# A change to a kernel

A Trainium2 kernel in Tile for eight cores. Each change is traced through the code before it is run; then its result is given, and at the end why.

## The inputs

From the reference program:

~~~python
D_MODEL = 1024
BATCH = 1
SEQ = 512
DEPTH = 1
SSM_WIDTH = 512
SSM_GROUP = 16
SSM_GROUPS = SSM_WIDTH // SSM_GROUP
SSM_STATE = 64
DT_MIN = 0.001
DT_MAX = 0.1
N_HEADS = 8
N_KV_HEADS = 2
HEAD_DIM = 64
Q_PER_KV = N_HEADS // N_KV_HEADS
ATTN_WIDTH = N_HEADS * HEAD_DIM
KV_WIDTH = N_KV_HEADS * HEAD_DIM
WINDOW = 128
BLOCK = 128
SPLITS = (SSM_WIDTH,
          SSM_WIDTH + ATTN_WIDTH,
          SSM_WIDTH + ATTN_WIDTH + KV_WIDTH,
          SSM_WIDTH + ATTN_WIDTH + 2 * KV_WIDTH,
          SSM_WIDTH + ATTN_WIDTH + 2 * KV_WIDTH + D_MODEL)
IN_COLS = SSM_WIDTH + ATTN_WIDTH + 2 * KV_WIDTH + 2 * D_MODEL
N_GROUPS = 4
EXPERTS_PER_GROUP = 4
N_EXPERTS = N_GROUPS * EXPERTS_PER_GROUP
TOP_K = 2
D_EXPERT = 256
EPS = 1e-6
NEG = -1e30
kernel_name = "hybrid_s5_swa_sink_hmoe"
~~~

The reference program's inputs, by name, type and shape, before any split over the cores:

~~~text
x: bfloat16 [1, 512, 1024]
norm_mix: bfloat16 [1, 1024]
w_in: bfloat16 [1, 1024, 3328]
ssm_lam_re: bfloat16 [1, 32, 64]
ssm_lam_im: bfloat16 [1, 32, 64]
ssm_log_dt: bfloat16 [1, 32]
ssm_b_re: bfloat16 [1, 32, 64, 16]
ssm_b_im: bfloat16 [1, 32, 64, 16]
ssm_c_re: bfloat16 [1, 32, 16, 64]
ssm_c_im: bfloat16 [1, 32, 16, 64]
ssm_d: bfloat16 [1, 512]
w_ssm_glu_val: bfloat16 [1, 512, 1024]
w_ssm_glu_gate: bfloat16 [1, 512, 1024]
q_norm: bfloat16 [1, 64]
k_norm: bfloat16 [1, 64]
attn_sinks: bfloat16 [1, 8]
w_attn_up: bfloat16 [1, 512, 1024]
w_out: bfloat16 [1, 1024, 1024]
norm_ffn: bfloat16 [1, 1024]
w_coarse: bfloat16 [1, 1024, 4]
w_fine: bfloat16 [1, 1024, 16]
w_expert_up: bfloat16 [1, 16, 1024, 512]
w_expert_down: bfloat16 [1, 16, 256, 1024]
~~~

## The kernel

This version passes the check below. Parts that the changes do not touch are left out, as marked.

~~~python
import numpy as np
import ml_dtypes
import concourse.bass as bass
from concourse import mybir
F32 = mybir.dt.float32
BF = mybir.dt.bfloat16
ACT = mybir.ActivationFunctionType
ALU = mybir.AluOpType
AX = mybir.AxisListType
ALL = [list(range(8))]
EIGHT = ("core_a", "core_b", "hbm")
EPS = 1e-6
TWO_PI = 6.283185
MAGIC = 12582912.0
def input_shard_spec():
    return {
        "ssm_lam_re": (None, EIGHT, None),
        "ssm_lam_im": (None, EIGHT, None),
        "ssm_log_dt": (None, EIGHT),
        "ssm_b_re": (None, EIGHT, None, None),
        "ssm_b_im": (None, EIGHT, None, None),
        "ssm_c_re": (None, EIGHT, None, None),
# ... lines 23 to 57 left out
def kernel(tc, ins, outs):
    nc = tc.nc
    out = outs[0]
    V, S, G, T, SY = nc.vector, nc.scalar, nc.gpsimd, nc.tensor, nc.sync
# ... lines 62 to 70 left out
    ) as PS:
        def mm(name="mm"):
            return PS.tile([128, 512], F32, name=name, tag="mm", bufs=2)
        def sm(name="sm", dt=F32):
            return PS.tile([128, 512 if dt == F32 else 1024], dt, name=name, tag="sm", bufs=3)
        def gt_(name):
            return PS.tile([128, 512], F32, name=name, tag="gt", bufs=1)
        def yy(name):
            return PS.tile([128, 2, 512], F32, name=name, tag="yy", bufs=1)
        win = ins["w_in"][0].rearrange("(k p) c -> p k c", p=128)
        xt = P.tile([128, 4, 1024], BF, name="xt", tag="xt_pk")
        xr = ins["x"][0].rearrange("(b p) d -> p b d", p=128)
        w1 = P.tile([128, 8, 256], BF, name="w1", tag="w1")
        cst = P.tile([128, 256], F32, name="cst")
        cb = P.tile([128, 512], BF, name="cb")
        nat = P.tile([12, 128], BF, name="nat")
        nat2 = P.tile([10, 128], BF, name="nat2")
        ldt = P.tile([2, 2], BF, name="ldt")
        bri = P.tile([128, 2, 2, 16], BF, name="bri")
        cn = P.tile([32, 2, 128], BF, name="cn")
        dd = P.tile([16, 4], BF, name="dd")
        sinkb = P.tile([128, 1], BF, name="sinkb")
        zsel = P.tile([64, 4, 240], BF, name="zsel")
        S.dma_start(out=cb[:], in_=cbdram[:])
        SY.dma_start(out=xt[:, 0, :], in_=xr[:, 0, :])
        S.dma_start(out=nat[0:8, :], in_=ins["norm_mix"][0].rearrange("(k p) -> k p", p=128))
        for i, n in enumerate(("ssm_lam_re", "ssm_lam_im")):
            S.dma_start(out=nat[8 + 2 * i : 10 + 2 * i, :], in_=ins[n][0].rearrange("(j g) s -> j (g s)", j=2))
        S.dma_start(out=cst[:], in_=cdram[:])
        for i, n in enumerate(("ssm_b_re", "ssm_b_im")):
            S.dma_start(out=bri[:, i], in_=ins[n][0].rearrange("(j g) s h -> (g s) j h", j=2))
        G.dma_start(out=ldt[:], in_=ins["ssm_log_dt"][0].rearrange("(j g) -> g j", j=2))
        for i, n in enumerate(("ssm_c_re", "ssm_c_im")):
            for j in range(2):
                G.dma_start(
                    out=cn[16 * j : 16 * j + 16, i, :].rearrange("h (g s) -> h g s", g=2),
                    in_=ins[n][0, 2 * j : 2 * j + 2].rearrange("g h s -> h g s"),
                )
        V.memset(nat2[:], 0.0)
        offs = (pid * 64 + 512, (pid // 4) * 64 + 1024, (pid // 4) * 64 + 1152, pid * 64)
        for i, o in enumerate(offs):
            SY.dma_start(out=w1[:, :, 64 * i : 64 * i + 64], in_=win[:, :, bass.ds(o, 64)])
        for b in range(1, 4):
            SY.dma_start(out=xt[:, b, :], in_=xr[:, b, :])
        SY.dma_start(out=nat2[0:8, :], in_=ins["norm_ffn"][0].rearrange("(k p) -> k p", p=128))
        SY.dma_start(out=nat2[8:9, 0:64], in_=ins["q_norm"][:, :])
        SY.dma_start(out=nat2[9:10, 0:64], in_=ins["k_norm"][:, :])
        SY.dma_start(out=sinkb[:], in_=ins["attn_sinks"][0:1, 0:1].to_broadcast([128, 1]))
        SY.dma_start(out=dd[:], in_=ins["ssm_d"][0].rearrange("(g h) -> h g", h=16))
        bias = P.tile([128, 256], BF, name="bias")
        gsel = P.tile([64, 3, 128], BF, name="gsel")
        SY.dma_start(out=bias[:], in_=bdram[bass.ds(pid, 1)].rearrange("o p n -> (o p) n"))
        SY.dma_start(out=zsel[:], in_=zdram[:])
        SY.dma_start(out=gsel[:], in_=gdram[bass.ds(pid, 1)].rearrange("o p i n -> (o p) i n"))
        wgs = [P.tile([128, 8, 1024], BF, name=f"wg{i}", tag=f"wg{i}") for i in range(2)]
        for h in range(4):
            SY.dma_start(
                out=wgs[h // 2][:, :, 512 * (h % 2) : 512 * (h % 2) + 512], in_=win[:, :, 1280 + 512 * h : 1792 + 512 * h]
            )
        wz = [P.tile([128, 4, 1024], BF, name=f"wz{i}", tag=f"wz{i}") for i in range(3)]
        for i, n in ((2, "w_attn_up"), (1, "w_ssm_glu_gate"), (0, "w_ssm_glu_val")):
            for r in range(8):
                SY.dma_start(
                    out=wz[i][16 * r : 16 * r + 16],
                    in_=ins[n][0, 64 * r : 64 * r + 64].rearrange("(g h) d -> h g d", h=16),
                )
        wo = P.tile([128, 8, 1024], BF, name="wo")
        for h in range(2):
            SY.dma_start(
                out=wo[:, 4 * h : 4 * h + 4], in_=ins["w_out"][0, 512 * h : 512 * h + 512].rearrange("(k p) d -> p k d", p=128)
            )
        wrb = P.tile([128, 8, 20], BF, name="wrb")
        SY.dma_start(out=wrb[:, :, 0:4], in_=ins["w_coarse"][0].rearrange("(k p) c -> p k c", p=128))
        SY.dma_start(out=wrb[:, :, 4:20], in_=ins["w_fine"][0].rearrange("(k p) c -> p k c", p=128))
        identf = cst[:, 0:128]
        mask8 = cst[:, 128:136]
        csel = cst[:, 136:152]
        tau = cst[:, 152:169]
        cgrid = cst[:, 169:233]
        mhalf = cst[:, 233:249]
        identb = cb[:, 0:128]
        m8e = cb[:, 128:256]
        selq = cb[0:2, 256:384]
        onesb = cb[:, 384:512]
        kz = P.tile([16, 4, 2, 240], BF, name="kz")
        G.memset(kz[:], 0.0)
        pe = [P.tile([128, 2, 256], F32, name=f"pe{i}", tag=f"pe{i}") for i in range(2)]
        G.memset(pe[0][:, 0, 0:128], 0.0)
        ET = mybir.EngineType
        order = tc.manual_schedule(engines={ET.PE, ET.Activation, ET.DVE})
        order.__enter__()
        pn = sm("pn", BF)
        T.transpose(pn[:, 0:12], nat[:], identb[0:12, 0:12])
        prm = P.tile([128, 12], F32, name="prm")
        V.tensor_copy(prm[:], pn[:, 0:12])
        gmix = prm[:, 0:8]
        lamf = prm[:, 8:12].rearrange("p (i j) -> p i j", i=2)
        pdt = mm("pdt")
        T.matmul(pdt[:, 0:2], selq, ldt[:], start=True, stop=True)
        dt = P.tile([128, 2], F32, name="dt")
        S.activation(dt[:], pdt[:, 0:2], ACT.Exp)
        ldv = P.tile([128, 2, 2], F32, name="ldv")
        V.tensor_tensor(ldv[:], lamf, dt[:].unsqueeze(1).to_broadcast([128, 2, 2]), op=ALU.mult)
        vt = P.tile([128, 2], F32, name="vt")
        V.tensor_scalar(vt[:], ldv[:, 1, :], 1.0 / (2 * np.pi), None, op0=ALU.mult)
        mag = P.tile([128, 2, 17], F32, name="mag")
        for j in range(2):
            S.activation(mag[:, j, :], tau, ACT.Exp, scale=ldv[:, 0, j : j + 1])
        v8 = P.tile([128, 2], F32, name="v8")
        v8r = P.tile([128, 2], F32, name="v8r")
        V.tensor_scalar(v8[:], vt[:], 8.0, None, op0=ALU.mult)
        V.tensor_scalar(v8r[:], v8[:], MAGIC, MAGIC, op0=ALU.add, op1=ALU.subtract)
        V.tensor_tensor(v8[:], v8[:], v8r[:], op=ALU.subtract)
        NP = 81
        ph = P.tile([128, 2, 2, NP], F32, name="ph")
        phr = P.tile([128, 2, 2, NP], F32, name="phr")
        sc = P.tile([128, 2, 2, NP], F32, name="sc")
        for j in range(2):
            V.tensor_scalar(ph[:, 0, j, 0:17], tau, vt[:, j : j + 1], None, op0=ALU.mult)
            V.tensor_scalar(ph[:, 0, j, 17:81], cgrid, v8[:, j : j + 1], None, op0=ALU.mult)
        V.tensor_scalar(ph[:, 1], ph[:, 0], 0.25, None, op0=ALU.add)
        V.tensor_scalar(phr[:], ph[:], MAGIC, MAGIC, op0=ALU.add, op1=ALU.subtract)
        V.tensor_tensor(ph[:], ph[:], phr[:], op=ALU.subtract)
        S.activation(sc[:], ph[:], ACT.Sin, scale=TWO_PI)
        xT = P.tile([128, 8, 512], BF, name="xT", tag="xT_e4")
        w1h = P.tile([128, 8, 256], BF, name="w1h", tag="w1h")
        w1l = P.tile([128, 8, 256], BF, name="w1l")
        ssx = P.tile([128, 4], F32, name="ssx")
        junk = P.tile([128, 1024], BF, name="junk")
        def xtr(b):
            bs = slice(128 * b, 128 * b + 128)
            pt = sm("pt", BF)
            for k in range(8):
                T.transpose(pt[:, 128 * k : 128 * k + 128], xt[:, b, 128 * k : 128 * k + 128], identb)
            dst, src = xT[:, :, bs], pt[:].rearrange("p (k n) -> p k n", k=8)
            if b % 2:
                V.tensor_copy(dst, src)
            else:
                S.copy(dst, src)
        def wsplit(ks):
            for k in ks:
                S.activation(w1h[:, k, :], w1[:, k, :], ACT.Copy, scale=gmix[:, k : k + 1])
                V.scalar_tensor_tensor(
                    w1l[:, k, :], w1[:, k, :], gmix[:, k : k + 1], w1h[:, k, :], op0=ALU.mult, op1=ALU.subtract
                )
        def xsq(b):
            S.activation(junk[:], xt[:, b, :], ACT.Square, accum_out=ssx[:, b : b + 1])
        pjt = yy("pj")
        pj = [pjt[:, h] for h in range(2)]
        def proj(b):
            bs = slice(128 * b, 128 * b + 128)
            n = 0
            for w in (w1h, w1l):
                for k in range(8):
                    T.matmul(
                        pj[b // 2][:, 256 * (b % 2) : 256 * (b % 2) + 192],
                        xT[:, k, bs],
                        w[:, k, 0:192],
                        start=(n == 0),
                        stop=(n == 15),
                    )
                    n += 1
        xtr(0)
        pn2 = sm("pn2", BF)
        for i in range(2):
            T.transpose(pn2[:, 32 * i : 32 * i + 32], cn[:, i, :], identb[0:32, 0:32])
        cf = P.tile([128, 2, 2, 16], F32, name="cf")
        nci_t = P.tile([128, 2, 16], F32, name="nci")
        V.tensor_copy(cf[:].rearrange("p a b c -> p (a b c)"), pn2[:, 0:64])
        V.tensor_scalar(nci_t[:], cf[:, 1], -1.0, None, op0=ALU.mult)
        wsplit(range(4))
        lb = P.tile([128, 2, 2, 17], F32, name="lb")
        V.tensor_tensor(lb[:, 0], sc[:, 1, :, 0:17], mag[:], op=ALU.mult)
        V.tensor_tensor(lb[:, 1], sc[:, 0, :, 0:17], mag[:], op=ALU.mult)
        xtr(1)
        wsplit(range(4, 8))
        xtr(2)
        xtr(3)
        proj(0)
        proj(1)
        pn3 = sm("pn3", BF)
        T.transpose(pn3[:, 0:10], nat2[:], identb[0:10, 0:10])
        for b in range(4):
            xsq(b)
        prm2 = P.tile([128, 10], F32, name="prm2")
        V.tensor_copy(prm2[:], pn3[:, 0:10])
        g2 = prm2[:, 0:8]
        sink = P.tile([128, 1], F32, name="sink")
        gq = P.tile([64, 1], F32, name="gq")
        V.tensor_copy(sink[:], sinkb[:])
        V.tensor_scalar(gq[:], prm2[0:64, 8:9], prm2[0:64, 9:10], 0.125, op0=ALU.mult, op1=ALU.mult)
        lr, li = lamf[:, 0, :], lamf[:, 1, :]
        t2 = P.tile([128, 10, 2], F32, name="t2")
        den, nr, bwr, bwi = t2[:, 7], t2[:, 0], t2[:, 8], t2[:, 9]
        V.tensor_scalar(nr, lb[:, 0, :, 1], -1.0, None, op0=ALU.add)
        ni = lb[:, 1, :, 1]
        V.tensor_tensor(t2[:, 1], lr, lr, op=ALU.mult)
        V.tensor_tensor(t2[:, 2], li, li, op=ALU.mult)
        V.tensor_tensor(den, t2[:, 1], t2[:, 2], op=ALU.add)
        V.reciprocal(den, den)
        V.tensor_tensor(t2[:, 1], nr, lr, op=ALU.mult)
        V.tensor_tensor(t2[:, 2], ni, li, op=ALU.mult)
        V.tensor_tensor(t2[:, 3], t2[:, 1], t2[:, 2], op=ALU.add)
        V.tensor_tensor(t2[:, 4], ni, lr, op=ALU.mult)
        V.tensor_tensor(t2[:, 5], nr, li, op=ALU.mult)
        V.tensor_tensor(t2[:, 6], t2[:, 4], t2[:, 5], op=ALU.subtract)
        V.tensor_tensor(bwr, t2[:, 3], den, op=ALU.mult)
        V.tensor_tensor(bwi, t2[:, 6], den, op=ALU.mult)
        lw = P.tile([128, 2, 2, 8], F32, name="lw")
        la = P.tile([128, 2, 2, 8], F32, name="la")
# ... lines 281 to 284 left out
        V.tensor_tensor(la[:, 0], lie, wi_b, op=ALU.mult)
        V.tensor_tensor(lw[:, 0], lw[:, 0], la[:, 0], op=ALU.subtract)
        V.tensor_tensor(lw[:, 1], lre, wi_b, op=ALU.mult)
        V.tensor_tensor(la[:, 1], lie, wr_b, op=ALU.mult)
        V.tensor_tensor(lw[:, 1], lw[:, 1], la[:, 1], op=ALU.add)
        brif = P.tile([128, 2, 2, 16], F32, name="brif")
        G.tensor_copy(brif[:], bri[:])
        qc = P.tile([128, 2, 2, 9, 16], F32, name="qc")
        qct = P.tile([128, 2, 9, 16], F32, name="qct")
        R9 = [128, 2, 9, 16]
        ar = lb[:, 0, :, 0:9].unsqueeze(3).to_broadcast(R9)
        ai = lb[:, 1, :, 0:9].unsqueeze(3).to_broadcast(R9)
        cr = cf[:, 0].unsqueeze(2).to_broadcast(R9)
        ci = cf[:, 1].unsqueeze(2).to_broadcast(R9)
        nci = nci_t[:].unsqueeze(2).to_broadcast(R9)
        G.tensor_tensor(qc[:, 0], ar, cr, op=ALU.mult)
        G.tensor_tensor(qct[:], ai, ci, op=ALU.mult)
        G.tensor_tensor(qc[:, 0], qc[:, 0], qct[:], op=ALU.subtract)
        G.tensor_tensor(qct[:], ai, cr, op=ALU.mult)
        G.tensor_tensor(qc[:, 1], ar, nci, op=ALU.mult)
        G.tensor_tensor(qc[:, 1], qc[:, 1], qct[:], op=ALU.subtract)
        pb = P.tile([128, 2, 2, 8, 16], F32, name="pb")
        pbt = P.tile([128, 2, 8, 16], F32, name="pbt")
        R8 = [128, 2, 8, 16]
        lwr = lw[:, 0].unsqueeze(3).to_broadcast(R8)
        lwi = lw[:, 1].unsqueeze(3).to_broadcast(R8)
        br = brif[:, 0].unsqueeze(2).to_broadcast(R8)
        bi = brif[:, 1].unsqueeze(2).to_broadcast(R8)
        def prep_pb():
            V.tensor_tensor(pb[:, 0], lwr, br, op=ALU.mult)
            V.tensor_tensor(pbt[:], lwi, bi, op=ALU.mult)
            V.tensor_tensor(pb[:, 0], pb[:, 0], pbt[:], op=ALU.subtract)
            V.tensor_tensor(pb[:, 1], lwr, bi, op=ALU.mult)
            V.tensor_tensor(pbt[:], lwi, br, op=ALU.mult)
            V.tensor_tensor(pb[:, 1], pb[:, 1], pbt[:], op=ALU.add)
        qch = P.tile([128, 2, 2, 9, 16], BF, name="qch")
        qcl = P.tile([128, 2, 2, 9, 16], BF, name="qcl")
        pbh7 = P.tile([128, 2, 2, 16], BF, name="pbh7")
        pbl7 = P.tile([128, 2, 2, 16], BF, name="pbl7")
        def prep_hl():
            S.copy(qch[:], qc[:])
            G.tensor_tensor(qcl[:], qc[:], qch[:], op=ALU.subtract)
            V.tensor_copy(pbh7[:], pb[:, :, :, 7, :])
            V.tensor_tensor(pbl7[:], pb[:, :, :, 7, :], pbh7[:], op=ALU.subtract)
        msx = P.tile([128, 4], F32, name="msx")
        epm = P.tile([128, 4], F32, name="epm")
        rx = P.tile([128, 4], F32, name="rx")
        V.tensor_scalar(msx[:], ssx[:], 1.0 / 1024, EPS, op0=ALU.mult, op1=ALU.add)
        V.tensor_scalar(epm[:], msx[:], EPS, None, op0=ALU.mult)
        G.tensor_tensor(rx[:], msx[:], mhalf[:, 0:4], op=ALU.pow)
        mt = P.tile([128, 4, 2, 128], BF, name="mt")
        kzf = P.tile([16, 4, 128], F32, name="kzf")
        ddf = P.tile([16, 4], F32, name="ddf")
        G.tensor_copy(ddf[:], dd[:])
        def prep_k():
            kp = [gt_("kp0"), mm("kp1")]
            for j in range(2):
                for q in range(2):
                    hp = slice(64 * q, 64 * q + 64)
                    n = 0
                    for i in range(2):
                        for a, c in ((pbh7, qch), (pbh7, qcl), (pbl7, qch)):
                            T.matmul(
                                kp[q][0:16, 128 * j : 128 * j + 128],
                                a[hp, i, j, :],
                                c[hp, i, j, 0:8, :].rearrange("p a b -> p (a b)"),
                                start=(n == 0),
                                stop=(n == 5),
                            )
                            n += 1
            kq = kzf[:].rearrange("p (j q) n -> p q j n", q=2)
            for q in range(2):
                S.copy(kq[:, q], kp[q][0:16, 0:256].rearrange("p (j n) -> p j n", j=2))
            for g in range(4):
                V.scalar_tensor_tensor(
                    kzf[:, g, 0:16], identf[0:16, 0:16], ddf[:, g : g + 1], kzf[:, g, 0:16], op0=ALU.mult, op1=ALU.add
                )
            S.copy(kz[:, :, 0, 112:240], kzf[:])
            G.tensor_tensor(kz[:, :, 1, 112:240], kzf[:], kz[:, :, 0, 112:240], op=ALU.subtract)
            for t in range(8):
                G.dma_start(out=mt[16 * t : 16 * t + 16], in_=kz[:, :, :, 112 - 16 * t : 240 - 16 * t])
        pbTh = P.tile([128, 4, 128], BF, name="pbTh")
        pbTl = P.tile([128, 4, 128], BF, name="pbTl")
        def prep_pbT():
            pp = sm("pp")
            for i in range(2):
                for j in range(2):
                    c0 = 128 * (2 * i + j)
                    T.transpose(pp[:, c0 : c0 + 128], pb[:, i, j].rearrange("p a b -> p (a b)"), identf)
            ppv = pp[:].rearrange("p (a n) -> p a n", a=4)
            S.copy(pbTh[:], ppv)
            V.tensor_tensor(pbTl[:], ppv, pbTh[:], op=ALU.subtract)
        decay = P.tile([128, 2, 2, 64], F32, name="decay")
        def prep_decay():
            for i in range(2):
                G.tensor_copy(decay[:, i], mag[:, :, 8:9].to_broadcast([128, 2, 64]))
            G.memset(decay[:, :, :, 0:1], 0.0)
        crr = P.tile([128, 4, 16], F32, name="crr")
        crh = P.tile([128, 4, 16], BF, name="crh")
        crl = P.tile([128, 4, 16], BF, name="crl")
        r128 = P.tile([128, 64], F32, name="r128")
        rown = P.tile([128, 64], F32, name="rown")
        mown = P.tile([128, 128], BF, name="mown")
        def prep_r():
            V.tensor_tensor(
                crr[:],
                csel.unsqueeze(1).to_broadcast([128, 4, 16]),
                rx[:].unsqueeze(2).to_broadcast([128, 4, 16]),
                op=ALU.mult,
            )
            V.tensor_copy(crh[:], crr[:])
            V.tensor_tensor(crl[:], crr[:], crh[:], op=ALU.subtract)
            G.tensor_copy(mown[:], mask8[:, bass.ds(pid, 1)].to_broadcast([128, 128]))
            pr = sm("pr")
            for c0, m in ((0, m8e), (64, mown[:])):
                for b in range(4):
                    o = pr[:, c0 + 16 * b : c0 + 16 * b + 16]
                    T.matmul(o, m, crh[:, b, :], start=True, stop=False)
                    T.matmul(o, m, crl[:, b, :], start=False, stop=True)
            V.tensor_copy(r128[:], pr[:, 0:64])
            V.tensor_copy(rown[:], pr[:, 64:128])
        qT = P.tile([64, 512], F32, name="qT")
        kT = P.tile([64, 512], F32, name="kT")
        vv = P.tile([128, 4, 64], F32, name="vv")
        ysend = P.tile([64, 8, 2, 64], BF, name="ysend")
        H = [dict() for _ in range(2)]
        def at_stats(h):
            d = H[h]
            p3 = pj[h].rearrange("p (b n) -> p b n", b=2)
            d["p3"] = p3
            sq = W.tile([128, 2, 128], F32, name="sq")
            S.activation(sq[:], p3[:, :, 0:128], ACT.Square)
            ss = P.tile([128, 2, 2], F32, name=f"ss{h}")
            V.tensor_reduce(
                ss[:].rearrange("p b i -> p (b i)"),
                sq[:].rearrange("p b (i n) -> p (b i) n", i=2),
                axis=AX.X,
                op=ALU.add,
            )
            V.scalar_tensor_tensor(
                ss[:],
                ss[:],
                1.0 / 64,
                epm[:, 2 * h : 2 * h + 2].unsqueeze(2).to_broadcast([128, 2, 2]),
                op0=ALU.mult,
                op1=ALU.add,
            )
            rs = P.tile([128, 2, 2], F32, name=f"rs{h}")
            G.tensor_tensor(
                rs[:].rearrange("p b i -> p (b i)"), ss[:].rearrange("p b i -> p (b i)"), mhalf[:, 0:4], op=ALU.pow
            )
            d["rs"] = rs
        def at_qk(h):
            d = H[h]
            rs, p3 = d["rs"], d["p3"]
            qk = W.tile([128, 2, 2, 64], F32, name="qk")
            V.tensor_tensor(
                qk[:],
                p3[:, :, 0:128].rearrange("p b (i n) -> p b i n", i=2),
                rs[:].unsqueeze(3).to_broadcast([128, 2, 2, 64]),
                op=ALU.mult,
            )
            pq = sm("pq")
            for j in range(2):
                T.transpose(pq[:, 128 * j : 128 * j + 128], qk[:, j].rearrange("p i n -> p (i n)"), identf)
            hs = slice(256 * h, 256 * h + 256)
            S.activation(qT[:, hs], pq[0:64, 0:256], ACT.Copy, scale=gq[:])
            V.tensor_copy(kT[:, hs], pq[64:128, 0:256])
        def at_score(h):
            d = H[h]
            s2 = sm("s2")
            for j in range(2):
                b = 2 * h + j
                lo = 0 if b else 128
                o = s2[:, 256 * j + lo : 256 * j + 256]
                T.matmul(o, identb, bias[:, lo:256], start=True, stop=False)
                T.matmul(o, qT[:, 128 * b : 128 * b + 128], kT[:, 128 * b - 128 + lo : 128 * b + 128], start=False, stop=True)
            d["s2"] = s2
        def at_soft(h):
            d = H[h]
            s2 = d["s2"]
            rxb = rx[:, 2 * h : 2 * h + 2].unsqueeze(2)
            V.tensor_tensor(
                vv[:, 2 * h : 2 * h + 2, :], d["p3"][:, :, 128:192], rxb.to_broadcast([128, 2, 64]), op=ALU.mult
            )
            mx = P.tile([128, 5, 2], F32, name=f"mx{h}")
            if h:
                V.tensor_reduce(mx[:, 0], s2[:].rearrange("p (b n) -> p b n", b=2), axis=AX.X, op=ALU.max)
            else:
                V.tensor_reduce(mx[:, 0, 0:1], s2[:, 128:256], axis=AX.X, op=ALU.max)
                V.tensor_reduce(mx[:, 0, 1:2], s2[:, 256:512], axis=AX.X, op=ALU.max)
            V.tensor_scalar(mx[:, 1], mx[:, 0], sink[:], -1.0, op0=ALU.max, op1=ALU.mult)
            for j in range(2):
                lo = 0 if 2 * h + j else 128
                S.activation(
                    pe[h][:, j, lo:256],
                    s2[:, 256 * j + lo : 256 * j + 256],
                    ACT.Exp,
                    bias=mx[:, 1, j : j + 1],
                    accum_out=mx[:, 2, j : j + 1],
                )
            S.activation(mx[:, 3], mx[:, 1], ACT.Exp, bias=sink[:])
            V.tensor_tensor(mx[:, 2], mx[:, 2], mx[:, 3], op=ALU.add)
            V.reciprocal(mx[:, 4], mx[:, 2])
            V.tensor_tensor(pe[h][:], pe[h][:], mx[:, 4].unsqueeze(2).to_broadcast([128, 2, 256]), op=ALU.mult)
        def at_pv(h):
            pp2 = sm("pp2")
            lo = 0 if h else 1
            pT = W.tile([128, 4, 128], F32, name="pT", tag="usx")
            for j in range(lo, 4):
                T.transpose(
                    pp2[:, 128 * j : 128 * j + 128], pe[h][:, j // 2, 128 * (j % 2) : 128 * (j % 2) + 128], identf
                )
            S.copy(pT[:, lo:4].rearrange("p a n -> p (a n)"), pp2[:, 128 * lo : 512])
            yp = sm("yp")
            for j in range(2):
                b = 2 * h + j
                l0 = 0 if b else 1
                for i in range(l0, 2):
                    T.matmul(
                        yp[0:64, 128 * j : 128 * j + 128], vv[:, b - 1 + i, :], pT[:, 2 * j + i, :], start=(i == l0), stop=(i == 1)
                    )
            src = yp[0:64, 0:256].rearrange("p (c t) -> p t c", t=8)
            cs = slice(32 * h, 32 * h + 32)
            S.copy(ysend[:, :, 0, cs], src)
            V.tensor_tensor(ysend[:, :, 1, cs], src, ysend[:, :, 0, cs], op=ALU.subtract)
        uhl = P.tile([64, 8, 2, 64], BF, name="uhl")
        uu = P.tile([128, 4, 64], F32, name="uu")
        uuh = P.tile([128, 4, 64], BF, name="uuh")
        uul = P.tile([128, 4, 64], BF, name="uul")
        D = {}
        def s5_u():
            src = pu[0:64, :].rearrange("p (c t) -> p t c", t=8)
            S.copy(uhl[:, :, 0, :], src)
            V.tensor_tensor(uhl[:, :, 1, :], src, uhl[:, :, 0, :], op=ALU.subtract)
        def s5_sel():
            us = mm("us")
            for g in range(4):
                for t in range(8):
                    for l in range(2):
                        T.matmul(
                            us[:, 64 * g : 64 * g + 64],
                            zsel[:, g, 112 - 16 * t : 240 - 16 * t],
                            uhl[:, t, l, :],
                            start=(t == 0 and l == 0),
                            stop=(t == 7 and l == 1),
                        )
            u4 = us[:, 0:256].rearrange("p (g c) -> p g c", g=4)
            V.tensor_tensor(uu[:], u4, r128[:].unsqueeze(1).to_broadcast([128, 4, 64]), op=ALU.mult)
            S.copy(uuh[:], uu[:])
            V.tensor_tensor(uul[:], uu[:], uuh[:], op=ALU.subtract)
        def s5_p():
            pin = mm("pin")
            pin4 = pin[:, 0:256].rearrange("p (i j c) -> p i j c", i=2, j=2)
            for q in range(2):
                for i in range(2):
                    for j in range(2):
                        for n, (a, u) in enumerate(((pbTh, uuh), (pbTh, uul), (pbTl, uuh))):
                            T.matmul(
                                pin4[64 * q : 64 * q + 64, i, j, :],
                                a[:, 2 * i + j, 64 * q : 64 * q + 64],
                                u[:, 2 * j + q, :],
                                start=(n == 0),
                                stop=(n == 2),
                            )
            D["pin4"] = pin4
        sth = P.tile([128, 2, 2, 64], BF, name="sth")
        stl = P.tile([128, 2, 2, 64], BF, name="stl")
        def s5_scan():
            pin4 = D["pin4"]
            cosb = sc[:, 1, :, 17:81].unsqueeze(1).to_broadcast([128, 2, 2, 64])
            sinb = sc[:, 0, :, 17:81].unsqueeze(1).to_broadcast([128, 2, 2, 64])
            ra = P.tile([128, 2, 2, 64], F32, name="ra")
            rb_ = P.tile([128, 2, 2, 64], F32, name="rb_")
            rot = P.tile([128, 2, 2, 64], F32, name="rot")
            scn = P.tile([128, 2, 2, 64], F32, name="scn")
            st = P.tile([128, 2, 2, 64], F32, name="st")
            V.tensor_tensor(ra[:], pin4, cosb, op=ALU.mult)
            V.tensor_tensor(rb_[:], pin4, sinb, op=ALU.mult)
            V.tensor_tensor(rot[:, 0], ra[:, 0], rb_[:, 1], op=ALU.add)
            V.tensor_tensor(rot[:, 1], ra[:, 1], rb_[:, 0], op=ALU.subtract)
            fl = lambda a: a[:].rearrange("p a b c -> p (a b c)")
            V.tensor_tensor_scan(fl(scn), fl(decay), fl(rot), 0.0, op0=ALU.mult, op1=ALU.add)
            V.tensor_tensor(ra[:], scn[:], cosb, op=ALU.mult)
            V.tensor_tensor(rb_[:], scn[:], sinb, op=ALU.mult)
            V.tensor_tensor(st[:, 0], ra[:, 0], rb_[:, 1], op=ALU.subtract)
            V.tensor_tensor(st[:, 1], ra[:, 1], rb_[:, 0], op=ALU.add)
            S.copy(sth[:], st[:])
            V.tensor_tensor(stl[:], st[:], sth[:], op=ALU.subtract)
        y2 = P.tile([128, 2, 128], F32, name="y2")
        z2 = P.tile([128, 2, 128], F32, name="z2")
        zsend = P.tile([128, 4, 2, 64], BF, name="zsend")
        def s5_out():
            yps = yy("yps")
            for q in range(2):
                hp = slice(64 * q, 64 * q + 64)
                for j in range(2):
                    g = 2 * j + q
                    o = yps[:, q, 64 * j : 64 * j + 64]
                    o1 = yps[:, q, 64 * j + 1 : 64 * j + 64]
                    for n, (l, u) in enumerate(((0, uuh), (0, uul), (1, uuh))):
                        T.matmul(o, mt[:, g, l, :], u[:, g, :], start=(n == 0), stop=False)
                    for i in range(2):
                        for n, (a, s) in enumerate(((qch, sth), (qch, stl), (qcl, sth))):
                            T.matmul(
                                o1,
                                a[hp, i, j, 1:9, :].rearrange("p a b -> p (a b)"),
                                s[hp, i, j, 0:63],
                                start=False,
                                stop=(i == 1 and n == 2),
                            )
            D["yps"] = yps
        def s5_gelu():
            ys = D["yps"][:, :, 0:128]
            S.activation(y2[:], ys, ACT.Square)
            V.tensor_scalar(y2[:], y2[:], 0.044715, 1.0, op0=ALU.mult, op1=ALU.add)
            V.tensor_tensor(y2[:], y2[:], ys, op=ALU.mult)
            S.activation(y2[:], y2[:], ACT.Tanh, scale=0.7978845608028654)
            V.scalar_tensor_tensor(z2[:], y2[:], 1.0, ys, op0=ALU.add, op1=ALU.mult)
            zv = zsend[:].rearrange("p (j q) l c -> p q j l c", q=2)
            for q in range(2):
                z3 = z2[:, q].rearrange("p (j c) -> p j c", j=2)
                S.copy(zv[:, q, :, 0, :], z3)
                V.tensor_tensor(zv[:, q, :, 1, :], z3, zv[:, q, :, 0, :], op=ALU.subtract)
        xo = P.tile([128, 8, 64], BF, name="xo")
        xg = P.tile([128, 8, 64], F32, name="xg")
        xgs = P.tile([128, 8, 2, 64], BF, name="xgs", tag="xgs")
        gates = P.tile([128, 2, 8, 64], F32, name="gates", tag="w1h")
        def own_x():
            G.tensor_copy(
                xo[:].unsqueeze(3), xT[:].rearrange("p k (c t) -> p k c t", t=8)[:, :, :, bass.ds(pid, 1)]
            )
            G.tensor_tensor(xg[:], xo[:], gmix.unsqueeze(2).to_broadcast([128, 8, 64]), op=ALU.mult)
            S.copy(xgs[:, :, 0, :], xg[:])
            G.tensor_tensor(xgs[:, :, 1, :], xg[:], xgs[:, :, 0, :], op=ALU.subtract)
        def chan(ps, w, src, n):
            for m in range(4):
                for k in range(n):
                    for l in range(2):
                        T.matmul(
                            ps[:, 64 * m : 64 * m + 64],
                            w[:, k, 128 * m : 128 * m + 128],
                            src[:, k, l, :],
                            start=(k == 0 and l == 0),
                            stop=(k == n - 1 and l == 1),
                        )
        def gate_mm(i, half):
            pg = gt_("pg")
            chan(pg, wgs[i][:, :, 512 * half : 512 * half + 512], xgs, 8)
            gv = gates[:, i, 4 * half : 4 * half + 4, :]
            V.tensor_tensor(
                gv,
                pg[:, 0:256].rearrange("p (m n) -> p m n", m=4),
                rown[:].unsqueeze(1).to_broadcast([128, 4, 64]),
                op=ALU.mult,
            )
            S.activation(gv, gv, ACT.Tanh, scale=0.5)
            c = 0.125 if i == 0 else 0.5
            G.tensor_scalar(gv, gv, c, c, op0=ALU.mult, op1=ALU.add)
        pu = mm("pu")
        def uproj(w, first):
            for k in range(8):
                T.matmul(pu[0:64, :], w[:, k, 192:256], xT[:, k, :], start=(first and k == 0), stop=(not first and k == 7))
        at_stats(0)
        proj(2)
        prep_pb()
        proj(3)
        uproj(w1h, True)
        at_qk(0)
        uproj(w1l, False)
        at_score(0)
        prep_r()
        at_stats(1)
        s5_u()
        prep_pbT()
        prep_hl()
        at_soft(0)
        s5_sel()
        at_qk(1)
        prep_k()
        at_score(1)
        at_pv(0)
        s5_p()
        at_soft(1)
        prep_decay()
        own_x()
        gate_mm(0, 0)
        s5_scan()
        at_pv(1)
        s5_out()
        s5_gelu()
        gate_mm(0, 1)
        gate_mm(1, 0)
        gate_mm(1, 1)
        wup = P.tile([128, 2, 8, 512], BF, name="wup", tag="wg0")
        wdn_t = P.tile([128, 4, 2, 1024], BF, name="wdn", tag="wg1")
        wdn = wdn_t[:, 0:2]
        for e in range(2):
            SY.dma_start(out=wup[:, e], in_=ins["w_expert_up"][0, e].rearrange("(k p) f -> p k f", p=128))
        for e in range(2):
            SY.dma_start(out=wdn[:, e], in_=ins["w_expert_down"][0, e].rearrange("(k p) d -> p k d", p=128))
        zr = P.tile([128, 4, 2, 64], BF, name="zr")
        yr = P.tile([128, 4, 2, 64], BF, name="yr")
        with tc.collective(replica_groups=ALL, shared_outs=[zr[:], yr[:]], sems=2) as cc:
            inc = cc.remote_dma_broadcast_einops(
                yr[:].rearrange("p g l c -> p g (l c)"),
                ysend[:].rearrange("p t l c -> p t (l c)"),
                remote_sem=cc.sems[0],
                rearrange="R (g h) S m -> S (R h) g m",
                sizes=dict(g=4, h=16),
            )
            cc.wait_inc(cc.sems[0], inc, acquire=[yr[:]])
            inc = cc.remote_dma_broadcast_einops(
                zr[:].rearrange("p g l c -> p (g l c)"),
                zsend[:].rearrange("p g l c -> p (g l c)"),
                remote_sem=cc.sems[1],
                rearrange="R (S h) m -> S (R h) m",
                sizes=dict(h=16),
            )
            cc.wait_inc(cc.sems[1], inc, acquire=[zr[:]])
        brn = P.tile([128, 3, 8, 64], F32, name="brn")
        ms = P.tile([128, 8, 2, 64], BF, name="ms", tag="xgs")
        for i, src in ((2, yr), (1, zr), (0, zr)):
            for half in range(2):
                pw = mm("pw")
                chan(pw, wz[i][:, :, 512 * half : 512 * half + 512], src, 4)
                p4 = pw[:, 0:256].rearrange("p (m n) -> p m n", m=4)
                hs = slice(4 * half, 4 * half + 4)
                bv = brn[:, i, hs, :]
                if i == 2:
                    V.tensor_tensor(bv, p4, gates[:, 1, hs, :], op=ALU.mult)
                elif i == 1:
                    S.activation(bv, p4, ACT.Tanh, scale=0.25)
                    V.scalar_tensor_tensor(bv, bv, 1.0, gates[:, 0, hs, :], op0=ALU.add, op1=ALU.mult)
                else:
                    V.tensor_tensor(bv, p4, brn[:, 1, hs, :], op=ALU.mult)
                    V.tensor_tensor(bv, bv, brn[:, 2, hs, :], op=ALU.add)
                    S.copy(ms[:, hs, 0, :], bv)
                    V.tensor_tensor(ms[:, hs, 1, :], bv, ms[:, hs, 0, :], op=ALU.subtract)
        wrh = P.tile([128, 8, 2, 20], BF, name="wrh")
        wrf = P.tile([128, 8, 20], F32, name="wrf")
        G.tensor_tensor(wrf[:], wrb[:], g2.unsqueeze(2).to_broadcast([128, 8, 20]), op=ALU.mult)
        G.tensor_copy(wrh[:, :, 0, :], wrf[:])
        G.tensor_tensor(wrh[:, :, 1, :], wrf[:], wrh[:, :, 0, :], op=ALU.subtract)
        x2 = P.tile([128, 8, 64], F32, name="x2", tag="pe0")
        x2h = P.tile([128, 8, 64], BF, name="x2h")
        x2l = P.tile([128, 8, 64], BF, name="x2l")
        xq = P.tile([128, 8, 64], BF, name="xq")
        x2g = P.tile([128, 8, 64], BF, name="x2g")
        for half in range(2):
            px = mm("px")
            for ks in ((0, 1, 2, 3), (4, 5, 6, 7)) if half == 0 else (range(8),):
                for m in range(4):
                    for k in ks:
                        for l in range(2):
# ... lines 740 to 746 left out
                            )
            hs = slice(4 * half, 4 * half + 4)
            xv = x2[:, hs, :]
            V.tensor_tensor(xv, px[:, 0:256].rearrange("p (m n) -> p m n", m=4), xo[:, hs, :], op=ALU.add)
            V.tensor_tensor(x2g[:, hs, :], xv, g2[:, hs].unsqueeze(2).to_broadcast([128, 4, 64]), op=ALU.mult)
            S.copy(x2h[:, hs, :], xv)
            S.activation(xq[:, hs, :], xv, ACT.Square)
            V.tensor_tensor(x2l[:, hs, :], xv, x2h[:, hs, :], op=ALU.subtract)
        h2 = P.tile([128, 2, 8, 4, 64], BF, name="h2", tag="wz2")
        with tc.collective(replica_groups=ALL, shared_outs=[h2[:]], sems=2) as cc:
# ... lines 757 to 766 left out
        for k in range(8):
            T.matmul(lq[0:64, 0:1], xq[:, k, :], onesb[:, 0:1], start=(k == 0), stop=(k == 7))
            T.matmul(
                lp[0:64, 0:40], x2h[:, k, :], wrh[:, k].rearrange("p l n -> p (l n)"), start=(k == 0), stop=False
            )
            T.matmul(lp[0:64, 0:20], x2l[:, k, :], wrh[:, k, 0, :], start=False, stop=(k == 7))
        r2 = P.tile([64, 1], F32, name="r2")
        r2m = P.tile([64, 1], F32, name="r2m")
        V.tensor_scalar(r2m[:], lq[0:64, 0:1], 1.0 / 1024, EPS, op0=ALU.mult, op1=ALU.add)
        G.tensor_tensor(r2[:], r2m[:], mhalf[0:64, 0:1], op=ALU.pow)
        lg = P.tile([64, 20], F32, name="lg")
        V.tensor_copy(lg[:], lp[0:64, 20:40])
        V.tensor_tensor(lg[:], lp[0:64, 0:20], lg[:], op=ALU.add)
        V.tensor_scalar(lg[:], lg[:], r2[:], None, op0=ALU.mult)
        cl = lg[:, 0:4]
        rt = P.tile([64, 8], F32, name="rt")
        cmax, csum, gp, m1, m2, ed, w1s, w2s = (rt[:, i : i + 1] for i in range(8))
        oh = P.tile([64, 4], F32, name="oh")
        ce = P.tile([64, 4], F32, name="ce")
        V.tensor_reduce(cmax, cl, axis=AX.X, op=ALU.max)
        V.tensor_scalar(oh[:], cl, cmax, None, op0=ALU.is_equal)
        V.tensor_scalar(ce[:], cl, cmax, None, op0=ALU.subtract)
        S.activation(ce[:], ce[:], ACT.Exp, accum_out=csum)
        fs4 = P.tile([64, 4, 4], F32, name="fs4")
        V.tensor_tensor(
# ... lines 792 to 796 left out
        fsel = P.tile([64, 4], F32, name="fsel")
        V.tensor_reduce(fsel[:], fs4[:], axis=AX.X, op=ALU.add)
        eq1 = P.tile([64, 4], F32, name="eq1")
        eq2 = P.tile([64, 4], F32, name="eq2")
        f2 = P.tile([64, 4], F32, name="f2")
        V.tensor_reduce(m1, fsel[:], axis=AX.X, op=ALU.max)
        V.tensor_scalar(eq1[:], fsel[:], m1, None, op0=ALU.is_equal)
        V.scalar_tensor_tensor(f2[:], eq1[:], -1e30, fsel[:], op0=ALU.mult, op1=ALU.add)
        V.tensor_reduce(m2, f2[:], axis=AX.X, op=ALU.max)
        V.tensor_tensor(ed, m2, m1, op=ALU.subtract)
        S.activation(ed, ed, ACT.Exp)
        V.tensor_scalar(eq2[:], f2[:], m2, None, op0=ALU.is_equal)
        V.reciprocal(gp, csum)
        V.tensor_scalar(gp, gp, r2[:], 0.5, op0=ALU.mult, op1=ALU.mult)
        V.tensor_scalar(w1s, ed, 1.0, None, op0=ALU.add)
        V.reciprocal(w1s, w1s)
        V.tensor_tensor(w1s, w1s, gp, op=ALU.mult)
        V.tensor_tensor(w2s, w1s, ed, op=ALU.mult)
        V.tensor_scalar(eq2[:], eq2[:], w2s, None, op0=ALU.mult)
        V.scalar_tensor_tensor(eq1[:], eq1[:], w1s, eq2[:], op0=ALU.mult, op1=ALU.add)
        gt = P.tile([64, 17], F32, name="gt")
        V.tensor_copy(gt[:, 0:1], r2[:])
# ... lines 819 to 824 left out
        ghl = P.tile([64, 64], BF, name="ghl")
        G.memset(ghl[:], 0.0)
        V.tensor_copy(ghl[:, 0:17], gt[:])
        V.tensor_tensor(ghl[:, 32:49], gt[:], ghl[:, 0:17], op=ALU.subtract)
        act = P.tile([128, 2, 2, 4, 8, 16], BF, name="act", tag="w1")
        sb3 = P.tile([128, 3, 512], F32, name="sb3")
        x2t = P.tile([128, 2, 256], F32, name="x2t", tag="pe1")
        gsend = P.tile([64, 64], BF, name="gsend")
        gall = P.tile([64, 8, 64], BF, name="gall")
        ef = [(e, f) for e in range(2) for f in range(2)]
        pgu = {}
        def up(e, f, i, dst):
            pgu[e, f, i] = dst
            c0 = 256 * i + 128 * f
            for k in range(8):
                T.matmul(
                    dst.rearrange("p (r n) -> p r n", r=8),
                    wup[:, e, k, c0 : c0 + 128],
                    h2[:, k // 4, :, k % 4, :],
                    start=(k == 0),
                    stop=(k == 7),
                )
        def evac(e, f):
            pg_, pu_ = pgu[e, f, 0], pgu[e, f, 1]
            gsx = W.tile([128, 512], F32, name="gsx")
            thx = W.tile([128, 512], F32, name="thx")
            usx = W.tile([128, 512], F32, name="usx", tag="usx")
            V.tensor_tensor(gsx[:], pg_, sb3[:, 0, :], op=ALU.mult)
            S.activation(thx[:], gsx[:], ACT.Tanh, scale=0.5)
            V.tensor_tensor(usx[:], pu_, sb3[:, 1 + e, :], op=ALU.mult)
            V.scalar_tensor_tensor(thx[:], thx[:], 1.0, gsx[:], op0=ALU.add, op1=ALU.mult)
            av = act[:, e, f].rearrange("q b s p -> q s b p")
            eng = V if (e, f) == (1, 1) else G
            v4 = lambda a: a[:].rearrange("q (s b p) -> q s b p", s=8, b=4)
            eng.tensor_tensor(av, v4(thx), v4(usx), op=ALU.mult)
        ptr = gt_("ptr")
        for k in range(8):
            x, y, kk = k // 4, (k // 2) % 2, k % 2
            T.transpose(ptr[64 * y : 64 * y + 64, 256 * x + 128 * kk : 256 * x + 128 * kk + 128], x2[:, k, :], identf)
        S.copy(x2t[:].rearrange("p x n -> p (x n)"), ptr[:])
        pair = yy("pgu")
        up(0, 0, 0, pair[:, 0])
        pgt = sm("pgt", BF)
        T.transpose(pgt[0:64, 0:64], ghl[:], identb[0:64, 0:64])
        V.tensor_copy(gsend[:], pgt[0:64, 0:64])
        up(0, 0, 1, pair[:, 1])
        with tc.collective(replica_groups=ALL, shared_outs=[gall[:]], sems=1, stream=1) as cc:
            inc = cc.remote_dma_broadcast_einops(gall[:], gsend[:], remote_sem=cc.sems[0], repeat="R p n -> S p R n")
            cc.wait_inc(cc.sems[0], inc, acquire=[gall[:]])
        up(0, 1, 0, mm("pga")[:])
        for i in range(3):
            pb3 = sm("pb3")
            T.matmul(pb3[:], gsel[:, i, :], gall[:].rearrange("p r n -> p (r n)"), start=True, stop=True)
            S.copy(sb3[:, i, :], pb3[:])
        evac(0, 0)
# ... lines 880 to 888 left out
        pk = P.tile([128, 4, 1024], BF, name="pk", tag="xt_pk")
        e4 = P.tile([128, 2, 8, 256], BF, name="e4", tag="xT_e4")
        fin = P.tile([128, 2, 256], BF, name="fin")
        fo = P.tile([128, 2, 8, 256], BF, name="fo", tag="wz2")
        nb = [0]
        def down(x, b):
            xs = slice(512 * x, 512 * x + 512)
            pd = sm("pd")
            for n, (e, f) in enumerate(ef):
                T.matmul(
                    pd[:],
                    act[:, e, f, b].rearrange("q s p -> q (s p)"),
                    wdn[:, e, f, xs],
                    start=(n == 0),
                    stop=(n == 3),
# ... lines 904 to 908 left out
        def swap(x):
            with tc.collective(replica_groups=ALL, shared_outs=[e4[:, x]], sems=1, stream=2 + x) as cc:
                inc = 0
                for y in range(2):
                    inc += cc.remote_dma_broadcast_einops(
                        e4[64 * y : 64 * y + 64, x],
                        pk[:, :, 512 * x + 256 * y : 512 * x + 256 * y + 256],
                        remote_sem=cc.sems[0],
                        rearrange="R (S p) b d -> S (b p) R d",
                        sizes=dict(S=8, p=16),
                    )
                cc.wait_inc(cc.sems[0], inc, acquire=[e4[:, x]])
        def total(x):
            pf = gt_("pf")
            for r in range(8):
                T.matmul(pf[:, 0:256], identb, e4[:, x, r, :], start=(r == 0), stop=(r == 7))
            V.tensor_tensor(fin[:, x, :], pf[:, 0:256], x2t[:, x, :], op=ALU.add)
            with tc.collective(replica_groups=ALL, shared_outs=[fo[:, x]], sems=1, stream=4 + x) as cc:
                inc = cc.remote_dma_broadcast_einops(
                    fo[:, x], fin[:, x, :], remote_sem=cc.sems[0], repeat="R p n -> S p R n"
                )
                cc.wait_inc(cc.sems[0], inc, acquire=[fo[:, x]])
# ... lines 931 to 945 left out
~~~

## The check

Each version is built for the chip and then run in the instruction-level simulator with its race detector on. The run must end, and the outputs must be finite and agree with the reference within bounds. A version can fail by a data race, a semaphore race, a deadlock, NaN or inf, wrong values, a read of memory that it has not written, or a refusal by the build. The simulator fills memory that was never written with NaN and refuses most reads of bytes that still belong to an earlier tile. Tile gives a tile its slot at its first write; tiles of one tag take their slots in the order in which the code first writes them, while other ready work may be reordered; a deadlock over slots is found when the kernel is built. The race detector takes semaphore waits and drains, with what follows from them, as order. Queue order serves between TensorE's matmuls and transposes, except in the row-tile case below; on another engine it does not order a compute instruction's write after an earlier compute instruction's read, whatever the distance. It also counts as data races, when nothing orders them, two engines on one PSUM bank and 32-partition quadrant, reads included; two matmuls from different row tiles of one tiling mode into one bank and quadrant; and two Pool instructions in which different Q7 cores both read or both write the same 16 partitions, the cores being counted from each operand's start partition. A wait on an engine's compute instruction covers its earlier compute instructions. Most reads of SBUF or PSUM bytes last written under another tensor's name are refused, padding included.

## Change 1, to the kernel above

~~~diff
--- before.py
+++ after.py
@@ -156,9 +156,11 @@
         G.memset(kz[:], 0.0)
         pe = [P.tile([128, 2, 256], F32, name=f"pe{i}", tag=f"pe{i}") for i in range(2)]
         G.memset(pe[0][:, 0, 0:128], 0.0)
-        ET = mybir.EngineType
-        order = tc.manual_schedule(engines={ET.PE, ET.Activation, ET.DVE})
+        order = tc.manual_schedule(engines={mybir.EngineType.PE})
         order.__enter__()
+        warm = P.tile([128, 1], F32, name="warm")
+        V.memset(warm[:], 0.0)
+        S.activation(warm[:], warm[:], ACT.Exp)
         pn = sm("pn", BF)
         T.transpose(pn[:, 0:12], nat[:], identb[0:12, 0:12])
         prm = P.tile([128, 12], F32, name="prm")
@@ -196,7 +198,7 @@
         w1h = P.tile([128, 8, 256], BF, name="w1h", tag="w1h")
         w1l = P.tile([128, 8, 256], BF, name="w1l")
         ssx = P.tile([128, 4], F32, name="ssx")
-        junk = P.tile([128, 1024], BF, name="junk")
+        gd = P.tile([128, 4, 128], F32, name="gd")
         def xtr(b):
             bs = slice(128 * b, 128 * b + 128)
             pt = sm("pt", BF)
@@ -214,7 +216,11 @@
                     w1l[:, k, :], w1[:, k, :], gmix[:, k : k + 1], w1h[:, k, :], op0=ALU.mult, op1=ALU.subtract
                 )
         def xsq(b):
-            S.activation(junk[:], xt[:, b, :], ACT.Square, accum_out=ssx[:, b : b + 1])
+            bs = slice(128 * b, 128 * b + 128)
+            gr = gt_("gr")
+            for k in range(8):
+                T.matmul(gr[:, 0:128], xT[:, k, bs], xT[:, k, bs], start=(k == 0), stop=(k == 7))
+            V.tensor_tensor(gd[:, b, :], gr[:, 0:128], identf, op=ALU.mult)
         pjt = yy("pj")
         pj = [pjt[:, h] for h in range(2)]
         def proj(b):
@@ -230,28 +236,32 @@
                         stop=(n == 15),
                     )
                     n += 1
+        wsplit(range(8))
         xtr(0)
         pn2 = sm("pn2", BF)
         for i in range(2):
             T.transpose(pn2[:, 32 * i : 32 * i + 32], cn[:, i, :], identb[0:32, 0:32])
+        xsq(0)
+        xtr(1)
+        xsq(1)
+        xtr(2)
+        xtr(3)
         cf = P.tile([128, 2, 2, 16], F32, name="cf")
         nci_t = P.tile([128, 2, 16], F32, name="nci")
         V.tensor_copy(cf[:].rearrange("p a b c -> p (a b c)"), pn2[:, 0:64])
         V.tensor_scalar(nci_t[:], cf[:, 1], -1.0, None, op0=ALU.mult)
-        wsplit(range(4))
         lb = P.tile([128, 2, 2, 17], F32, name="lb")
         V.tensor_tensor(lb[:, 0], sc[:, 1, :, 0:17], mag[:], op=ALU.mult)
         V.tensor_tensor(lb[:, 1], sc[:, 0, :, 0:17], mag[:], op=ALU.mult)
-        xtr(1)
-        wsplit(range(4, 8))
-        xtr(2)
-        xtr(3)
         proj(0)
         proj(1)
+        xsq(2)
+        xsq(3)
+        proj(2)
+        proj(3)
         pn3 = sm("pn3", BF)
         T.transpose(pn3[:, 0:10], nat2[:], identb[0:10, 0:10])
-        for b in range(4):
-            xsq(b)
+        V.tensor_reduce(ssx[:], gd[:], axis=AX.X, op=ALU.add)
         prm2 = P.tile([128, 10], F32, name="prm2")
         V.tensor_copy(prm2[:], pn3[:, 0:10])
         g2 = prm2[:, 0:8]
@@ -297,12 +307,6 @@
         cr = cf[:, 0].unsqueeze(2).to_broadcast(R9)
         ci = cf[:, 1].unsqueeze(2).to_broadcast(R9)
         nci = nci_t[:].unsqueeze(2).to_broadcast(R9)
-        G.tensor_tensor(qc[:, 0], ar, cr, op=ALU.mult)
-        G.tensor_tensor(qct[:], ai, ci, op=ALU.mult)
-        G.tensor_tensor(qc[:, 0], qc[:, 0], qct[:], op=ALU.subtract)
-        G.tensor_tensor(qct[:], ai, cr, op=ALU.mult)
-        G.tensor_tensor(qc[:, 1], ar, nci, op=ALU.mult)
-        G.tensor_tensor(qc[:, 1], qc[:, 1], qct[:], op=ALU.subtract)
         pb = P.tile([128, 2, 2, 8, 16], F32, name="pb")
         pbt = P.tile([128, 2, 8, 16], F32, name="pbt")
         R8 = [128, 2, 8, 16]
@@ -310,6 +314,13 @@
         lwi = lw[:, 1].unsqueeze(3).to_broadcast(R8)
         br = brif[:, 0].unsqueeze(2).to_broadcast(R8)
         bi = brif[:, 1].unsqueeze(2).to_broadcast(R8)
+        def prep_qc():
+            V.tensor_tensor(qc[:, 0], ar, cr, op=ALU.mult)
+            V.tensor_tensor(qct[:], ai, ci, op=ALU.mult)
+            V.tensor_tensor(qc[:, 0], qc[:, 0], qct[:], op=ALU.subtract)
+            V.tensor_tensor(qct[:], ai, cr, op=ALU.mult)
+            V.tensor_tensor(qc[:, 1], ar, nci, op=ALU.mult)
+            V.tensor_tensor(qc[:, 1], qc[:, 1], qct[:], op=ALU.subtract)
         def prep_pb():
             V.tensor_tensor(pb[:, 0], lwr, br, op=ALU.mult)
             V.tensor_tensor(pbt[:], lwi, bi, op=ALU.mult)
@@ -646,43 +657,35 @@
             for k in range(8):
                 T.matmul(pu[0:64, :], w[:, k, 192:256], xT[:, k, :], start=(first and k == 0), stop=(not first and k == 7))
         at_stats(0)
-        proj(2)
         prep_pb()
-        proj(3)
         uproj(w1h, True)
         at_qk(0)
         uproj(w1l, False)
+        prep_pbT()
+        at_stats(1)
+        prep_qc()
+        s5_u()
         at_score(0)
         prep_r()
-        at_stats(1)
-        s5_u()
-        prep_pbT()
+        at_qk(1)
+        s5_sel()
+        at_soft(0)
         prep_hl()
-        at_soft(0)
-        s5_sel()
-        at_qk(1)
         prep_k()
         at_score(1)
+        s5_p()
+        own_x()
         at_pv(0)
-        s5_p()
         at_soft(1)
         prep_decay()
-        own_x()
-        gate_mm(0, 0)
         s5_scan()
+        gate_mm(1, 0)
         at_pv(1)
+        gate_mm(1, 1)
         s5_out()
         s5_gelu()
+        gate_mm(0, 0)
         gate_mm(0, 1)
-        gate_mm(1, 0)
-        gate_mm(1, 1)
-        wup = P.tile([128, 2, 8, 512], BF, name="wup", tag="wg0")
-        wdn_t = P.tile([128, 4, 2, 1024], BF, name="wdn", tag="wg1")
-        wdn = wdn_t[:, 0:2]
-        for e in range(2):
-            SY.dma_start(out=wup[:, e], in_=ins["w_expert_up"][0, e].rearrange("(k p) f -> p k f", p=128))
-        for e in range(2):
-            SY.dma_start(out=wdn[:, e], in_=ins["w_expert_down"][0, e].rearrange("(k p) d -> p k d", p=128))
         zr = P.tile([128, 4, 2, 64], BF, name="zr")
         yr = P.tile([128, 4, 2, 64], BF, name="yr")
         with tc.collective(replica_groups=ALL, shared_outs=[zr[:], yr[:]], sems=2) as cc:
@@ -702,6 +705,15 @@
                 sizes=dict(h=16),
             )
             cc.wait_inc(cc.sems[1], inc, acquire=[zr[:]])
+        wup = P.tile([128, 2, 8, 512], BF, name="wup", tag="wg0")
+        wdn_t = P.tile([128, 4, 2, 1024], BF, name="wdn", tag="wg1")
+        wdn = wdn_t[:, 0:2]
+        G.tensor_copy(wup[:, :, 0, 0:1].rearrange("p e n -> p (e n)"), zr[:, 0, 0, 0:2])
+        G.tensor_copy(wdn[:, :, 0, 0:1].rearrange("p e n -> p (e n)"), zr[:, 0, 0, 0:2])
+        for e in range(2):
+            SY.dma_start(out=wup[:, e], in_=ins["w_expert_up"][0, e].rearrange("(k p) f -> p k f", p=128))
+        for e in range(2):
+            SY.dma_start(out=wdn[:, e], in_=ins["w_expert_down"][0, e].rearrange("(k p) d -> p k d", p=128))
         brn = P.tile([128, 3, 8, 64], F32, name="brn")
         ms = P.tile([128, 8, 2, 64], BF, name="ms", tag="xgs")
         for i, src in ((2, yr), (1, zr), (0, zr)):
~~~

### Trace

1. Hunks in order.
 - (a) `manual_schedule` keeps only PE. `ET` goes. A `[128,1]` F32 tile `warm` is added.
 - (b) `junk` (2048 B) becomes `gd` (4*128*4 = 2048 B).
 - (c) `xsq` becomes eight matmuls into `gr` (tag gt, one bank) and a VectorE multiply by `identf`.
 - (d) `wsplit`, `xtr`, `xsq` and `proj` are reordered. `ssx` comes from one `tensor_reduce`.
 - (e) The six `qc` operations move from GpSimd to VectorE as `prep_qc`.
 - (f) The phase calls are reordered, with gates now (1,0), (1,1), (0,0), (0,1).
 - (g) `wup` and `wdn` move behind the first collective, each with a GpSimd copy from `zr` as first writer.

2. `warm`: `V.memset(warm[:], 0.0)` fills it, then `S.activation(warm[:], warm[:], ACT.Exp)` gives 1. Nothing reads it later. Tile orders the two by dependency. SBUF growth is one small tile. `ET` has no other use in the printed lines; the region around the schedule's exit is left out.

3. The Gram matrix. `T.matmul(gr[:, 0:128], xT[:, k, bs], xT[:, k, bs], ...)` has K=128, M=128, N=128: 512 bytes of one bank. For k=0 start is true, k=1..6 accumulate, and k=7 stops. Entry (t,t) is the sum over 8*128 = 1024 channels of x squared, which is what the Square accumulation gave. The VectorE multiply has one PSUM input (`gr`) and one SBUF input (`identf`), which is legal. Off-diagonal values are finite and become zero. The reduce of `[128,4,128]` along X fills `ssx [128,4]`. Are all four blocks written first? `xsq(0)`, `xsq(1)`, `xsq(2)` and `xsq(3)` all precede it in the code, and each follows its own `xtr(b)`. Yes.

4. Does `gr` with one gt buffer collide? `gr` of b=1 takes the slot only after the multiply of b=0 has read it, so TensorE waits on VectorE. That multiply needs `gr` and `cst` only. The chain runs through b=3, then kp0, four `pg`, `ptr` and `pf`. It makes progress at each link.

5. The sm tag, three slots, early part: pn, pt0, pn2, pt1, pt2, pt3, pn3. When pt3 comes up, the slots may hold pn2 and pt2; pt1 has been copied by then, since `xsq(1)`, ahead of `xtr(2)` in TensorE order, reads that copy. `cf`, which releases pn2, is written after `xtr(3)` in the code. Could VectorE be stuck with the copy of pt3 ahead of `cf`? VectorE is no longer under the manual order, and the `cf` copy depends on pn2 alone, so it may go ahead. The copies of pt1 and pt2 also free slots without any later TensorE work. A cycle would need fixed VectorE order, which hunk (a) removes.

6. The same tag, later part, in TensorE order: pq0, pp, s2(0), pr, pq1, s2(1), pp2, yp, pp2', yp'. s2(0) is held until `at_soft(0)`, whose inputs are s2(0), `sink`, `rx` and pj: no later matmul. pr needs `crh`, `crl` and `mown`, all from vector or GpSimd work. For the second pair, s2(1), pp2 and yp fit three slots. yp waits for `pT`, which comes from pp2. No cycle appears.

7. The mm tag, two slots: pdt, pu, us, kp1, pin. `s5_u` frees pu after `uproj(w1l, False)`. us needs `uhl` and is freed by the `uu` multiply, which needs `r128` from the earlier `prep_r`. kp1 is freed by the copy to `kzf`. pin is freed by `s5_scan`. yy: pj is last read in `at_soft(1)`, before yps, in code order. The bank count stays 2+3+1+2 = 8.

8. pj groups: `proj(0)` uses columns 0:192 of bank 0 and `proj(1)` uses 256:448. The start of `proj(1)` clears bits, not data, as the Trainium skill's PSUM page states, and `proj(0)` has already stopped. `proj(2)` and `proj(3)` repeat this in bank 1. Moving them earlier means `at_stats(0)`, which reads bank 0, comes in code order after later matmuls into the other bank. This is harmless.

9. Producers before consumers in the new call order:
 - `prep_pb` precedes `prep_pbT`, `prep_hl` and `prep_k`.
 - `prep_qc` precedes `prep_hl`.
 - `prep_r` precedes `s5_sel` and the gates.
 - `own_x` precedes `gate_mm(1, 0)`.
 - `prep_decay` precedes `s5_scan`; `prep_k` and the scan precede `s5_out`.
 - `at_qk(1)` precedes `at_score(1)`; `vv` block 1 comes from `at_soft(0)`, before `at_pv(1)`.

 None reads an unwritten tile.

10. `prep_qc` on VectorE: operands are `[128,2,9,16]` broadcasts, of the same rank as those `prep_pb` gives VectorE, all starting at partition 0. `qct` is rewritten after `qc[:, 0]` has read it; that dependency is visible to Tile, which places the waits. `qch`/`qcl` read finished `qc`.

11. Gates. `gates` shares tag w1h; its first write is now the (1,0) multiply. The last readers of `w1h` are `proj(3)` and `uproj(w1h, True)`, both earlier in TensorE order. All four halves are written before `brn` reads them, and c still depends on i.

12. `wup` takes wg0, whose last reader is now `gate_mm(0, 1)`, before the collective. Its first write is `G.tensor_copy(wup[:, :, 0, 0:1]..., zr[:, 0, 0, 0:2])`: two BF elements per partition, 4096 elements apart. `wdn` has step 2048. Both steps fit 16 bits, all memory is SBUF, and both start at partition 0. Does `"p e n -> p (e n)"` merge legally? n has size 1, so the result is a single step of 4096 (or 2048) with count 2; a refusal would depend on the builder's treatment of a unit dimension, which nothing printed shows.

13. Is `zr` ready at that copy? `cc.wait_inc(cc.sems[1], inc, acquire=[zr[:]])` precedes it. Does the copy hold up its own send? `zsend` and `ysend` do not depend on `wup`, and the copy, which reads `zr`, depends on the `wait_inc` that stands behind both sends, so no cycle forms. The loads then overwrite `wup[:, e]` and `wdn[:, e]` for e=0,1 whole, seeds included, ordered as write after write. `up` and `down` read loaded weights.

14. Row tiles: `prep_k` still sends q=0 and q=1 to kp0 and kp1, separate banks. The new neighbours of K=64 matmuls use other banks, or a reused bank released by a reader's wait. No row-tile pair lands in one bank through the reorder.

15. Weighing. The riskiest new access is the seed copy into the `wg0` and `wg1` slots from `zr`; the acquire line and the full overwriting loads close it. The sm cycle is closed by the copies of pt1 and pt2, which free slots without any later TensorE work. Remaining doubt lies with the unit-dimension rearrange and the left-out lines. A pass is forecast.

Verdict before the run: it passes the check (chance of passing: 85 in 100).

### Result

The version passed the check.

## Why change 1 passed

A near version read memory that it had not written, or went out of bounds:

~~~text
concourse.bass_interp.WorkerFailure: Worker process crashed during simulation: 1 (exit code 1), 2 (exit code 1), 3 (exit code 1), 4 (exit code 1), 5 (exit code 1), 6 (exit code 1), 7 (exit code 1), 8 (exit code 1)
Worker 1 raised RuntimeError: Attempt to read data for sbuf tensor decay_434 (id: 72) accessed memory that's uninitialized
(The other workers' errors are in this exception's `raised`, and on stderr.)
~~~

From that version to this one (the hunks that bear on the fault; 7 others are left out):

~~~diff
--- before.py
+++ after.py
@@ -649,41 +658,33 @@
                 T.matmul(pu[0:64, :], w[:, k, 192:256], xT[:, k, :], start=(first and k == 0), stop=(not first and k == 7))
         at_stats(0)
+        prep_pb()
+        uproj(w1h, True)
         at_qk(0)
-        proj(2)
-        proj(3)
+        uproj(w1l, False)
+        prep_pbT()
+        at_stats(1)
+        prep_qc()
+        s5_u()
         at_score(0)
-        uproj(w1h, True)
-        uproj(w1l, False)
-        s5_u()
-        at_stats(1)
-        at_soft(0)
         prep_r()
         at_qk(1)
+        s5_sel()
+        at_soft(0)
+        prep_hl()
+        prep_k()
         at_score(1)
-        s5_sel()
+        s5_p()
+        own_x()
         at_pv(0)
         at_soft(1)
-        prep_pb()
-        prep_pbT()
-        s5_p()
+        prep_decay()
+        s5_scan()
+        gate_mm(1, 0)
         at_pv(1)
-        s5_scan()
-        prep_hl()
-        prep_k()
-        prep_decay()
+        gate_mm(1, 1)
         s5_out()
         s5_gelu()
-        own_x()
-        gate_mm(1, 0)
-        gate_mm(1, 1)
         gate_mm(0, 0)
         gate_mm(0, 1)
-        wup = P.tile([128, 2, 8, 512], BF, name="wup", tag="wg0")
-        wdn_t = P.tile([128, 4, 2, 1024], BF, name="wdn", tag="wg1")
-        wdn = wdn_t[:, 0:2]
-        for e in range(2):
-            SY.dma_start(out=wup[:, e], in_=ins["w_expert_up"][0, e].rearrange("(k p) f -> p k f", p=128))
-        for e in range(2):
-            SY.dma_start(out=wdn[:, e], in_=ins["w_expert_down"][0, e].rearrange("(k p) d -> p k d", p=128))
         zr = P.tile([128, 4, 2, 64], BF, name="zr")
         yr = P.tile([128, 4, 2, 64], BF, name="yr")
~~~

The place where the reorder could most easily break is a reader called ahead of its producer. These helper functions emit instructions when called, so the call list is the program order from which Tile takes its dependencies. `s5_scan` reads `decay` in `V.tensor_tensor_scan(fl(scn), fl(decay), fl(rot), ...)`. In the printed lines its only writers are the two `G.tensor_copy(decay[:, i], ...)` and the `G.memset` in `prep_decay`. This version calls `prep_decay()` and then `s5_scan()`, so the scan depends on those writes.

The near version called `s5_scan()` and then `prep_hl()`, `prep_k()`, `prep_decay()`. At the scan nothing had written `decay`, so Tile had no write to wait for. The message names exactly that tile: `decay_434 ... accessed memory that's uninitialized`. The rule comes from the check: unwritten memory may as a rule not be read. The other reordered producers also stand first: `prep_qc` before `prep_hl`, `prep_k` before `s5_out`, `prep_r` before `s5_sel`, and `own_x` before the gates.

The moved weight tiles are safe as well. `cc.wait_inc(cc.sems[1], inc, acquire=[zr[:]])` makes the later copies that read `zr` wait for the count, and the full loads then overwrite the seeds.

On a chip. No chip run of this version is shown, and a pass in the simulator leaves that open.

The trace in hindsight. The forecast was right. Step 9 decided it: it lists `prep_decay` before `s5_scan`, the order whose reversal stopped the near version, though step 15 ranked the seed copy as the riskier access. The recounts agree: 1024 channels per Gram diagonal, 2048 bytes for both `junk` and `gd`, eight PSUM banks, and seed steps of 4096 and 2048 elements. The result settles step 12's doubt, since the build accepts `"p e n -> p (e n)"` with a unit dimension, and it shows no cycle over the sm, mm or gt slots in this build. The schedule's exit that step 2 mentions is still not printed.

To carry over. When a change reorders calls to helper functions that emit instructions, list for each call the tiles it reads and check that the call writing each one stands earlier in the new list. Tile cannot supply a dependency on a write that comes later in the code.
